# A change to a kernel

A Trainium2 kernel in raw Bass. Each change is traced through the code before it is run; then its result is given, and at the end why.

## The inputs

From the reference program:

~~~python
D_MODEL = 1024
BATCH = 1
SEQ = 256
DEPTH = 1
GRID_W = 64
CTX_LEN = 256
N_MIXERS = 3
MIX_SHORTCONV = 0
MIX_HYENA = 1
MIX_ATTN = 2
CONV_W = 3
EPS = 1e-6
HY_ORDER = 2
HY_EMB = 33
HY_BANDS = (HY_EMB - 1) // 2
HY_FILTER_HIDDEN = 64
HY_FAST_DECAY = 0.3
HY_SLOW_DECAY = 1.5
HY_TARGET = 1e-2
HEAD_DIM = 128
N_Q_HEADS = D_MODEL // HEAD_DIM
N_KV_HEADS = 2
Q_PER_KV = N_Q_HEADS // N_KV_HEADS
AXIS_DIM = HEAD_DIM // 2
ROPE_THETA = 10000.0
Q_BLOCK = 128
N_EXPERTS = 16
EC_CAPACITY_FACTOR = 2
D_EXPERT = D_MODEL
POOL_WIDTH = D_MODEL // 2
POOL_WINDOWS = (2, 4, 8, 16)
POOL_GROUPS = len(POOL_WINDOWS)
POOL_GROUP_DIM = POOL_WIDTH // POOL_GROUPS
HEAD_DIM_2 = 64
ATTN_WIDTH = D_MODEL - POOL_WIDTH
ATTN_HEADS = ATTN_WIDTH // HEAD_DIM_2
MIX_WIDTH = POOL_WIDTH + ATTN_WIDTH
MOBA_BLOCK = 256
MOBA_TOPK = 3
Q_CHUNK = 128
MEM_LEN = 256
XATTN_HEADS = 4
XATTN_HEAD_DIM = D_MODEL // XATTN_HEADS
D_FF = 2816
CONV_WIDTH = 3
_drawn_inputs = setup_inputs
def setup_inputs(seed=0):
    out = dict(first_inputs(seed))
    for name, value in second_inputs(seed + 1).items():
        if name != "x":
            out[name + "_2"] = value
    return out
def setup_inputs(seed=0):
    import zlib
    import numpy as np
    out = dict(_drawn_inputs(seed))
    spreads = {}
    factors = {'ada_b': 3.322,
     'norm_g': 3.599,
     'q_norm_g_2': 5.714,
     'k_norm_g_2': 5.043,
     'norm_xattn_g_2': 5.977,
     'norm_mem_g_2': 4.188,
     'xq_norm_g_2': 5.873,
     'xk_norm_g_2': 6.696,
     'conv_b_2': 64.0,
     'pool_scale_2': 8.0,
     'norm_ffn_g_2': 8.0}
    for name, (base, spread) in spreads.items():
        noise = np.random.default_rng([zlib.crc32(name.encode()), seed]).standard_normal(out[name].shape)
        drawn = base * np.exp(spread * noise) if base else spread * noise
        out[name] = jnp.asarray(drawn.astype(out[name].dtype))
    for name, factor in factors.items():
        out[name] = (out[name] * factor).astype(out[name].dtype)
    return out
~~~

## The kernel

This version passes the check below. Parts that the changes do not touch are left out, as marked.

~~~python
from contextlib import ExitStack
import concourse.bass as bass
from concourse import mybir
F32 = mybir.dt.float32
F32R = mybir.dt.float32r
ACT = mybir.ActivationFunctionType
ALU = mybir.AluOpType
AX = mybir.AxisListType.X
P = 128
D = 1024
T = 256
KC = D // P
TT = T // P
EPS = 1e-6
RING = 3
N_EXPERTS = 16
CAP = 2 * T // N_EXPERTS
# ... lines 18 to 20 left out
HEADS, HD = 8, 64
# ... lines 22 to 26 left out
for _name, _n in (("c", KC), ("ada_b", 6 * KC), ("norm_g", 2 * KC), ("sc_conv", 3 * KC), ("norm_mem_g", KC),
                  ("router", KC * N_EXPERTS), ("norm_mix_g", KC), ("pool_scale", PG), ("q_norm_g", 1),
                  ("k_norm_g", 1), ("norm_xattn_g", KC), ("xq_norm_g", 2), ("xk_norm_g", 2), ("norm_ffn_g", KC),
                  ("conv_w", 3 * 2 * FC), ("conv_b", 2 * FC)):
# ... lines 31 to 35 left out
for _name, _n in (("ident", P), ("iota", CAP), ("rot", P), ("headmean", P), ("cos", T), ("sin", T),
                  ("causal", 3 * P), ("invcnt", PG * PAD)):
# ... lines 38 to 40 left out
BLOCKS = ["shift1", "scale1", "sc_b", "sc_c", "sc_v", "gate1", "sc_out", "shift2", "scale2", "gate2"]
MOE0 = len(BLOCKS)
# ... lines 43 to 46 left out
for _i, _name in enumerate(POST):
    SLOT[_name] = 1 + _i % 2
# ... lines 49 to 55 stand in the diff
    _at += _n
ADA = ["shift1", "scale1", "gate1", "shift2", "scale2", "gate2"]
LAST_FILL = {"sc_b": FILL["conv_b"] + 3, "sc_c": FILL["conv_c"] + 3, "sc_v": FILL["conv_v"] + 3,
             "sc_out": FILL["conv_out"] + 3, "in_uq": FILL["u"] + 1, "in_kv": FILL["v"] + 1,
             "mix_out": FILL["mix_out"] + 3, "xq": FILL["xq"] + 3, "xo": FILL["xo"] + 3}
# ... lines 61 to 81 stand in the diff
            return ctx.enter_context(nc.sbuf_tensor(name, shape, F32))
        def bank(name):
            return ctx.enter_context(nc.psum_tensor(name, [P, 512], F32))
        def sem(name):
            return ctx.enter_context(nc.semaphore(name))
        def overlay(*specs):
            with ExitStack() as place:
                return [place.enter_context(nc.sbuf_tensor(name, shape, F32R)) for name, shape in specs]
        ring, ffn_hi, ffn_lo = [], [], []
        y_hi, piece_hi, piece_lo, x_lo = overlay(("y_hi", [P, KC, T]), ("piece_hi", [P, STAGES, 512]),
                                                 ("piece_lo", [P, STAGES, 512]), ("x_lo", [P, KC, T]))
# ... lines 93 to 97 left out
        lat = sb("lat", [P, KC, T])
# ... lines 99 to 112 stand in the diff
        rstd = sb("rstd", [P, T])
# ... lines 114 to 121 left out
        mod = sb("mod", [P, 6 * KC])
        gain1 = sb("gain1", [P, KC])
# ... lines 124 to 129 left out
        def chunks(ap, n):
            return ap.rearrange("p (k t) -> p k t", k=n)
        x_rows = chunks(region_c[:, :], TT)
        mem_rows = chunks(region_b[:, 2304:4352], TT)
# ... lines 134 to 143 stand in the diff
        xs_e = chunks(region_c[:, 0:256], KC)
# ... lines 145 to 173 left out
        acc = [bank(f"acc{b}") for b in range(4)]
        misc = [bank(f"misc{b}") for b in range(4)]
        def vcol(name, i=0, n=None):
            at, size = VEC[name]
            return vec[:, at + i:at + (size if n is None else i + n)]
# ... lines 179 to 181 left out
        ident = table("ident")
        router = vcol("router").rearrange("p (k e) -> p k e", k=KC)
        s_vec, s_tab, s_x, s_mem, s_poolw = (sem(n) for n in ("vec_in", "tab_in", "x_in", "mem_in", "poolw_in"))
        landed = [sem(f"ring_landed{i}") for i in range(RING)]
        acc_done = [sem(f"acc_done{b}") for b in range(4)]
        acc_free = [sem(f"acc_free{b}") for b in range(4)]
        ones_set = sem("ones_set")
        silu_c_ready = sem("silu_c_ready")
        sq_ready, sq_used = sem("sq_ready"), sem("sq_used")
        mean_ready, mean_free = sem("mean_ready"), sem("mean_free")
        lat_ready = [sem(f"norm_in_ready{n}") for n in range(6)]
        h_scaled = sem("h_scaled")
        h_ready = [sem(f"h_ready{n}") for n in range(6)]
        ada_done, ada_rows_ready, ada_t_done, ada_read = (
            sem(n) for n in ("ada_rows_done", "ada_rows_ready", "ada_t_done", "ada_read"))
        cv_zeroed, conv_ready = (sem(n) for n in ("cv_zeroed", "conv_ready"))
        piece_hi_ready, piece_lo_ready, pieces_used = sem("piece_hi_ready"), sem("piece_lo_ready"), sem("pieces_used")
# ... lines 199 to 202 left out
        def block_wait(eng, name):
            eng.wait_ge(landed[SLOT[name]], 16 * LOADS[name])
# ... lines 205 to 210 left out
        def block_slot(name):
            return ring[SLOT[name]][:, :, :]
        def piece_used(eng, q):
            if PIECES[q][5] is None:
                eng.wait_ge(pieces_used, sum(p[5] is None for p in PIECES[:q + 1]))
            else:
                fill_done(eng, PIECES[q][5])
# ... lines 218 to 224 stand in the diff
        def fill_free(eng, n):
            if n >= 4:
                eng.wait_ge(acc_free[n % 4], n // 4)
        logits_done, exp_done, aff_ready, afft_done, slot_t_ready, slot_done = (
            sem(n) for n in ("logits_done", "aff_exp_done", "aff_ready", "aff_t_done", "slot_t_ready", "slot_done"))
# ... lines 230 to 237 stand in the diff
            sem(n) for n in ("gate_done", "up_done", "silu_ready", "hid_ready", "hid_t_done", "hid_t_ready",
                             "down_done", "ys_rows_ready"))
        scate_ready, scat_free = sem("scatter_e_ready"), sem("scatter_e_free")
# ... lines 241 to 257 left out
        x_hi_ready, x_lo_ready = sem("x_hi_ready"), sem("x_lo_ready")
# ... lines 259 to 274 left out
        def _(sp):
            def load_block(name):
                if name in BLOCKS[RING:]:
                    block_done(sp, BLOCKS[BLOCKS.index(name) - RING])
                elif name in POST[:2]:
                    sp.wait_ge((gate_done, up_done)[POST.index(name)], N_EXPERTS)
                elif name in POST:
                    block_done(sp, POST[POST.index(name) - 2])
# ... lines 283 to 293 stand in the diff
                sp.dma_start(ring[(MOE0 + j) % RING][:, :, :], wblock(w[0, 0])).then_inc(landed[(MOE0 + j) % RING], 16)
# ... lines 295 to 328 left out
        def _(pool):
            nc.gpsimd.memset(ones_d[:, :], 1.0 / D).then_inc(ones_set, 1)
            nc.gpsimd.memset(ones_x[:, :], 1.0 / XHD).then_inc(ones_set, 1)
            nc.gpsimd.memset(eps[:, :], EPS).then_inc(ones_set, 1)
# ... lines 333 to 338 stand in the diff
# ... lines 339 to 368 left out
        def _(pe):
            mm = nc.tensor.matmul
            def transpose_rows(rows, first):
                for f in range(4):
                    n = first + f
                    fill_free(pe, n)
                    for c in range(2):
                        for i in range(TT):
                            k = 2 * f + c
                            last = nc.tensor.transpose(acc[n % 4][:, c * T + i * P:c * T + (i + 1) * P],
                                                       rows[:, i, k * P:(k + 1) * P], ident)
                    last.then_inc(acc_done[n % 4], 1)
            def norm_mean(n_norm):
                if n_norm:
                    pe.wait_ge(mean_free, n_norm)
                for f in range(4):
                    pe.wait_ge(sq_ready, 4 * n_norm + f + 1)
                    for c in range(2):
                        last = mm(misc[0][:, 0:T], ones_d[:, :], sq[:, f % 2, c * T:(c + 1) * T],
                                  start=(f == 0 and c == 0), stop=(f == 3 and c == 1))
                    last.then_inc(sq_used, 1)
# ... lines 390 to 395 left out
            def ada_block(name, j):
                block_wait(pe, name)
                if j >= 2:
                    pe.wait_ge(ada_rows_ready, j - 1)
                rows_product(misc[1 + 2 * (j % 2)], block_slot(name),
                             lambda k: silu_c[:, k:k + 1].to_broadcast([P, CAP])).then_inc(ada_done, 1)
            def ada_columns(j):
                pe.wait_ge(ada_rows_ready, j + 1)
                if j:
                    pe.wait_ge(ada_read, j)
# ... lines 406 to 422 stand in the diff
                    last = mm(out, lhs, rhs, start=start and i == 0, stop=stop and i == 2, skip_group_check=True)
# ... lines 424 to 431 stand in the diff
# ... lines 432 to 478 left out
            ada_block("shift1", 0)
# ... lines 480 to 511 stand in the diff
                for c in range(4):
# ... lines 513 to 557 stand in the diff
                    for k in range(KC):
                        last = mm(misc[0][:, 0:T], kv_w[:, k, :], mem_n[:, k, :], start=(k == 0), stop=(k == KC - 1))
                else:
                    for i in range(TT):
                        for k in range(KC):
# ... lines 563 to 568 stand in the diff
                last.then_inc(hidt_done, 1)
# ... lines 570 to 575 stand in the diff
                    for j in range(4):
                        g = slice(CAP * j, CAP * (j + 1))
                        last = mm(acc[j][:, c * T:(c + 1) * T], ys_rows[g, c * P:(c + 1) * P], scat_e[g, :],
# ... lines 579 to 586 stand in the diff
# ... lines 587 to 596 left out
            def qk_mean_rot(j):
                pe.wait_ge(qkg_ready, j + 1)
                if j >= 2:
                    pe.wait_ge(qk_read, j - 1)
# ... lines 601 to 607 stand in the diff
            split_fill("u", 1)
# ... lines 609 to 662 left out
            def x_mean(x):
                pe.wait_ge(xsq_ready, x + 1)
                if x:
                    pe.wait_ge(xstd_ready, x)
                for c in range(2):
                    last = mm(misc[0][:, 0:T], ones_x[:, :], sq[:, x % 2, c * T:(c + 1) * T], start=(c == 0), stop=(c == 1))
                last.then_inc(xmean_done, 1)
# ... lines 670 to 688 left out
            def x_weigh(x):
# ... lines 690 to 692 left out
                for c in range(2):
                    for j in range(TT):
                        at = x * XHD + c * P
                        last = mm(misc[1][:, c * T:(c + 1) * T], v_mem[:, j, at:at + P], xprob_t[:, x % 2, j * T:(j + 1) * T],
# ... lines 697 to 703 stand in the diff
# ... lines 704 to 717 left out
            def ffn_up_step(s, par):
                first = isinstance(s, int) and s == 0
                if not isinstance(s, int) or s >= 2:
                    pe.wait_ge(conv2_done, s - 1)
                for g in range(2):
# ... lines 723 to 729 stand in the diff
# ... lines 730 to 755 left out
        def _(act):
            A = nc.scalar.activation
            act.dma_start(tab[:, :], io["tables"]).then_inc(s_tab, 16)
            def squares(n_norm, src, before={}):
                for f in range(4):
                    if f in before:
                        before[f]()
                    act.wait_ge(lat_ready[n_norm], f + 1)
                    m = 4 * n_norm + f
                    if m >= 2:
                        act.wait_ge(sq_used, m - 1)
                    A(sq[:, f % 2, :], src[:, 2 * f:2 * f + 2, :], ACT.Square).then_inc(sq_ready, 1)
            def deviation(n_norm):
                act.wait_ge(sq_used, 4 * (n_norm + 1))
                A(std[:, n_norm % 2, :], misc[0][:, 0:T], ACT.Sqrt, bias=eps[:, :]).then_inc(mean_free, 1)
            def piece_high(q, n=1):
                for q in range(q, q + n):
                    if q % 4 == 0:
# ... lines 774 to 780 stand in the diff
                for k in range(KC):
                    act.wait_ge(h_ready[n_norm], k + 1)
                    A(x_hi[:, k, :], h[:, k, :], ACT.Copy).then_inc(x_hi_ready, 1)
# ... lines 784 to 788 left out
            def ada_copy(j):
                act.wait_ge(ada_done, j + 1)
                if j >= 2:
                    act.wait_ge(ada_t_done, j - 1)
                A(ada_rows[:, j % 2, :], misc[1 + 2 * (j % 2)][:, 0:256], ACT.Copy).then_inc(ada_rows_ready, 1)
            ada_copy(0)
# ... lines 795 to 826 stand in the diff
                  accum_out=stat[:, 2 + i:3 + i]).then_inc(exp_done, 1)
# ... lines 828 to 846 stand in the diff
                act.wait_ge(hidt_done, e + 1)
# ... lines 848 to 854 stand in the diff
                if x >= 2:
                    act.wait_ge(kmean_done, x - 1)
                A(sq[:, x % 2, :], k_mem[:, 2 * x:2 * x + 2, :], ACT.Square).then_inc(ksq_ready, 1)
# ... lines 858 to 1014 left out
        def _(ve):
# ... lines 1016 to 1021 left out
            def norm(n_norm, src, dst, gain, scaled, base=0):
                ve.wait_ge(mean_free, n_norm + 1)
                then(V.reciprocal(rstd[:, :], std[:, n_norm % 2, :]))
                for k in range(KC):
                    V.scalar_tensor_tensor(out=dst[:, k, :], in0=src[:, k, :], scalar=gain[:, k:k + 1], in1=rstd[:, :],
                                           op0=ALU.mult, op1=ALU.mult).then_inc(scaled, 1)
# ... lines 1028 to 1042 stand in the diff
            def inverse_deviation(n_norm):
                ve.wait_ge(mean_free, n_norm + 1)
                then(V.reciprocal(rstd[:, :], std[:, n_norm % 2, :]))
            def ada_read_block(j):
                ve.wait_ge(ada_t_done, j + 1)
                first_copy = misc[2][:, 0:256].rearrange("p (c j s) -> p j c s", c=2, j=4)[:, :, :, 0]
                V.tensor_tensor(mod[:, j * KC:(j + 1) * KC].rearrange("p (j c) -> p j c", c=2), first_copy,
                                vcol("ada_b", j * KC, KC).rearrange("p (j c) -> p j c", c=2), ALU.add) \
                    .then_inc(ada_read, 1)
                ve.wait_ge(ada_read, j + 1)
# ... lines 1053 to 1062 left out
            ada_read_block(0)
# ... lines 1064 to 1080 stand in the diff
                                gate_c[:, pair, :], ALU.mult).then_inc(acc_free[n % 4], 1)
                ve.wait_ge(acc_free[n % 4], n // 4 + 1)
# ... lines 1083 to 1086 left out
                for w in (1, 2):
                    for k in range(2 * f, 2 * f + 2):
                        ins = V.scalar_tensor_tensor(out=conv[:, k, :], in0=cv[:, k, w:w + T], scalar=cw[:, w, k:k + 1],
                                                     in1=conv[:, k, :], op0=ALU.mult, op1=ALU.add)
# ... lines 1091 to 1098 stand in the diff
                    k = 2 * f + c
# ... lines 1100 to 1104 left out
                V.engine_nop().then_inc(lat_ready[N2], 1)
            ada_read_block(3)
            ada_read_block(4)
# ... lines 1108 to 1114 stand in the diff
            ve.wait_ge(exp_done, 2)
            then(V.reciprocal(stat[:, 6:8], stat[:, 2:4]))
            for i in range(TT):
# ... lines 1118 to 1123 stand in the diff
# ... lines 1124 to 1126 left out
# ... lines 1127 to 1134 stand in the diff
                                       ALU.is_equal)
            last.then_inc(sel_ready, 1)
            ve.wait_ge(sel_ready, 1)
            def gate_pair(p):
# ... lines 1139 to 1149 left out
            for k in range(1, KC, 2):
# ... lines 1151 to 1168 stand in the diff
                else:
                    V.tensor_copy(v_mem[:, :, bass.ds((e - N_EXPERTS // 2) * P, P)],
# ... lines 1171 to 1178 stand in the diff
                for c in range(2):
                    k = 2 * x + c
                    V.scalar_tensor_tensor(out=k_mem[:, k, :], in0=k_mem[:, k, :], scalar=vcol("xk_norm_g", c, 1),
# ... lines 1182 to 1188 stand in the diff
                ins = V.scalar_tensor_tensor(out=lat[:, k, :], in0=acc[k // 2][:, (k % 2) * T:(k % 2 + 1) * T],
                                             scalar=mod[:, 5 * KC + k:5 * KC + k + 1], in1=lat[:, k, :],
                                             op0=ALU.mult, op1=ALU.add)
# ... lines 1192 to 1198 stand in the diff
                return ap[:, None, :].to_broadcast([P, 2, T])
            for j in range(4):
                dst = (q_rot, k_rot)[j // 2][:, 2 * (j % 2):2 * (j % 2) + 2, :]
# ... lines 1202 to 1260 left out
            def add_to_lat(name, ready, before={}):
                for f in range(4):
# ... lines 1263 to 1266 left out
                    V.tensor_tensor(lat[:, 2 * f:2 * f + 2, :], acc[n % 4][:, :].rearrange("p (c t) -> p c t", c=2),
                                    lat[:, 2 * f:2 * f + 2, :], ALU.add).then_inc(ready, 1)
                ve.wait_ge(ready, 4)
            piece_low(PIECE["xq", 0], 2)
# ... lines 1271 to 1277 stand in the diff
                ve.wait_ge(xscore_done, x + 1)
# ... lines 1279 to 1328 left out
            for b in range(4):
# ... lines 1330 to 1336 stand in the diff
            ffn_low(1, 1, 1)
# ... lines 1338 to 1392 left out
        base, j = m // HD * HD, m % HD
# ... lines 1394 to 1429 left out
    feeds, io = {}, {}
# ... lines 1431 to 1433 left out
        io[name] = nc.dram_tensor(f"in_{name}", v.shape, F32, kind="ExternalInput").ap()
# ... lines 1435 to 1438 left out
~~~

## The check

Each version is built for the chip and then run in the instruction-level simulator with its race detector on. The run must end, and the outputs must be finite and agree with the reference within bounds. A version can fail by a data race, a semaphore race, a deadlock, NaN or inf, wrong values, a read of memory that it has not written, or a refusal by the build. The simulator fills memory that was never written with NaN and refuses most reads of bytes that still belong to an earlier tile.

## Change 1, to the kernel above

~~~diff
--- before.py
+++ after.py
@@ -49,7 +49,7 @@
     LOADS[_name] = len(range(SLOT[_name], MOE0 + 3 * N_EXPERTS, RING)) + _i // 2 + 1
 FILL = {}
 _at = 0
-for _name, _n in (("x_t", 4), ("mem_t", 4), ("conv_b", 4), ("conv_c", 4), ("conv_v", 4), ("conv_out", 4),
+for _name, _n in (("x_t", 4), ("conv_b", 4), ("conv_c", 4), ("conv_v", 4), ("conv_out", 4), ("mem_t", 4),
                   ("h2_rows", 4), ("gather", 8), ("q", 2), ("k", 2), ("u", 2), ("v", 2), ("pool", 2),
                   ("mix_out", 4), ("xq", 4), ("xo", 4), ("rows", 4)):
     FILL[_name] = _at
@@ -61,21 +61,23 @@
 STAGES = 4
 MIX_STEP = (1, 2, 3, 4, 5, 7, 9, 11)
 PIECES, PIECE = [], {}
-for _name, _f in ([("q", 0), ("q", 1), ("k", 0), ("u", 0), ("u", 1), ("k", 1), ("v", 0), ("v", 1)] +
+for _name, _f in ([(_n, _f) for _n in ("conv_b", "conv_c", "conv_v", "conv_out") for _f in range(4)] +
+                  [("q", 0), ("q", 1), ("k", 0), ("u", 0), ("u", 1), ("k", 1), ("v", 0), ("v", 1)] +
                   [("mix_out", _k) for _k in range(KC)] + [("xq", _f) for _f in range(4)] + [("xo", _k) for _k in range(KC)]):
     PIECE[_name, _f] = len(PIECES)
     if _name in ("mix_out", "xo"):
         for _i in range(2):
             PIECES.append((_name, _f, 1, 512 * _i, 512, FILL[_name] + 2 * _i + 1 if _f == KC - 1 else None))
         continue
-    _block, _c0 = {"u": ("in_uq", 0), "q": ("in_uq", 4), "k": ("in_kv", 0), "v": ("in_kv", 4), "xq": ("xq", 0)}[_name]
+    _block, _c0 = {"conv_b": ("sc_b", 0), "conv_c": ("sc_c", 0), "conv_v": ("sc_v", 0), "conv_out": ("sc_out", 0), "u": ("in_uq", 0), "q": ("in_uq", 4), "k": ("in_kv", 0), "v": ("in_kv", 4), "xq": ("xq", 0)}[_name]
     for _i in range(4):
         _done = FILL[_name] + _f if _i == 3 else None
         if _name == "v":
             PIECES.append((_block, 2 * _i, 2, P * _c0 + 256 * _f, 256, _done))
         else:
             PIECES.append((_block, 4 * (_i % 2), 4, P * (_c0 + 2 * _f + _i // 2), P, _done))
-N1, NMEM, N2, NMIX, NXATT, NFFN = range(6)
+POST_PIECES = PIECE["q", 0]
+N1, N2, NMEM, NMIX, NXATT, NFFN = range(6)
 def program(nc, io):
     with ExitStack() as ctx:
         def sb(name, shape):
@@ -99,14 +101,19 @@
         h = sb("h", [P, KC, T])
         (x_hi,) = overlay(("x_hi", [P, KC, T]))
         mem_n = sb("mem_n", [P, KC, T])
+        (early_hi,) = overlay(("early_piece_hi", [P, STAGES, 512]))
+        (gather_lo,) = overlay(("h2_rows_lo", [P, TT, D]))
         k_mem = sb("k_mem", [P, KC, T])
+        (early_lo,) = overlay(("early_piece_lo", [P, STAGES, 512]))
         v_mem = sb("v_mem", [P, TT, D])
         act_hi, act_lo = overlay(("act_hi", [P, 2, T]), ("act_lo", [P, 2, T]))
         kv_w = sb("kv_w", [P, KC, P])
         region_a = sb("region_a", [P, 4096])
         region_b = sb("region_b", [P, 4352])
         (y_lo,) = overlay(("y_lo", [P, KC, T]))
+        (gather_hi,) = overlay(("h2_rows_hi", [P, TT, D]))
         region_c = sb("region_c", [P, 2048])
+        (sel_r,) = overlay(("sel", [P, 1024]))
         region_s = sb("region_s", [P, 2048])
         sq = sb("sq", [P, 2, 512])
         std = sb("std", [P, 2, T])
@@ -134,10 +141,9 @@
         gate_b = chunks(region_a[:, 0:2048], KC)
         gate_c = chunks(region_a[:, 2048:4096], KC)
         cv = chunks(region_b[:, 0:KC * (T + 2)], KC)
-        conv = chunks(region_c[:, :], KC)
-        sel = region_s[:, 0:1024].rearrange("p (i e s) -> p i e s", i=TT, s=CAP)
+        conv = h
+        sel = sel_r[:, :].rearrange("p (i e s) -> p i e s", i=TT, s=CAP)
         sel_g = region_s[:, 1024:2048].rearrange("p (b i e j s) -> p b i e j s", b=2, i=TT, e=2, j=4)
-        h2_rows = chunks(region_c[:, :], TT)
         ada_rows = chunks(region_s[:, 0:512], 2)
         xs = chunks(region_a[:, :], KC)
         scatter = region_b[:, 0:N_EXPERTS * T].rearrange("p (e t) -> p e t", e=N_EXPERTS)
@@ -218,7 +224,8 @@
         def piece_raw(q):
             name, k, nk, n, cols, _ = PIECES[q]
             return block_slot(name)[:, k:k + nk, n:n + cols]
-        def piece_of(parts, q):
+        def piece_part(part, q):
+            parts = ((early_hi, early_lo), (piece_hi, piece_lo))[q >= POST_PIECES][part]
             return parts[:, q % STAGES, :].rearrange("p (k n) -> p k n", k=PIECES[q][2])
         def fill_done(eng, n):
             eng.wait_ge(acc_done[n % 4], n // 4 + 1)
@@ -230,8 +237,7 @@
         negmax_r = sem("router_negmax")
         sel_ready, selg_ready, rows_ready, xs_ready, scat_t_done, scat_ready = (
             sem(n) for n in ("sel_ready", "sel_g_ready", "h2_rows_ready", "xs_ready", "scatter_t_done", "scatter_ready"))
-        logits_read = sem("logits_read")
-        slot_read = sem("slot_read")
+        rows_hi = sem("h2_rows_hi_ready")
         y_zeroed = sem("y_zeroed")
         xs_free, xse_ready = sem("xs_e_free"), sem("xs_e_ready")
         gate_done, up_done, silu_ready, hid_ready, hidt_done, hidt_ready, down_done, ysr_ready = (
@@ -283,11 +289,10 @@
                 sp.dma_start(block_slot(name), wblock(stream[name])).then_inc(landed[SLOT[name]], 16)
             sp.dma_start(x_rows, io["x"][0].rearrange("(i p) d -> p i d", p=P)).then_inc(s_x, 16)
             sp.dma_start(vec[:, :], io["vectors"]).then_inc(s_vec, 16)
-            for name in BLOCKS[:2]:
+            for name in BLOCKS:
                 load_block(name)
-            sp.dma_start(mem_rows, io["mem"][0].rearrange("(i p) d -> p i d", p=P)).then_inc(s_mem, 16)
-            for name in BLOCKS[2:]:
-                load_block(name)
+                if name == "sc_c":
+                    sp.dma_start(mem_rows, io["mem"][0].rearrange("(i p) d -> p i d", p=P)).then_inc(s_mem, 16)
             experts = (io["moe_w_gate"], io["moe_w_up"], io["moe_w_down"])
             for j, w in enumerate(experts):
                 block_done(sp, BLOCKS[MOE0 + j - RING])
@@ -333,6 +338,7 @@
             nc.gpsimd.memset(cv[:, :, 0:1], 0.0).then_inc(cv_zeroed, 1)
             nc.gpsimd.memset(cv[:, :, T + 1:T + 2], 0.0).then_inc(cv_zeroed, 1)
             xkv = io["w_xkv"][0]
+            block_wait(pool, "sc_b")
             pool.dma_start(pool_w[:, :, :], io["pool_w"][0].rearrange("g c n -> c g n")).then_inc(s_poolw, 16)
             pool.dma_start(kv_w[:, :, :], wblock(xkv[:, 0:P])).then_inc(kvw_in, 16)
             with pool.Fori(1, N_EXPERTS) as e:
@@ -406,17 +412,6 @@
                 for c in range(2):
                     last = nc.tensor.transpose(misc[2][:, c * P:(c + 1) * P], ada_rows[:, j % 2, c * P:(c + 1) * P], ident)
                 last.then_inc(ada_t_done, 1)
-            def dense_fill(slot_ap, src, n, cols):
-                fill_free(pe, n)
-                for ci, c in enumerate(cols):
-                    for k in range(KC):
-                        last = mm(acc[n % 4][:, ci * T:(ci + 1) * T], slot_ap[:, k, c * P:(c + 1) * P], src[:, k, :],
-                                  start=(k == 0), stop=(k == KC - 1))
-                last.then_inc(acc_done[n % 4], 1)
-            def dense(name, src, first, order=range(4)):
-                block_wait(pe, name)
-                for j, f in enumerate(order):
-                    dense_fill(block_slot(name), src, first + j, (2 * f, 2 * f + 1))
             def split_mm(out, w, x, start, stop, swap=False):
                 for i, (a, b) in enumerate(((0, 0), (0, 1), (1, 0))):
                     lhs, rhs = (x[b], w[a]) if swap else (w[a], x[b])
@@ -424,8 +419,8 @@
                 return last
             def parts(q):
                 pe.wait_ge(piece_lo_ready, q + 1)
-                return piece_of(piece_hi, q), piece_of(piece_lo, q)
-            def split_fill(name, f, x_base=None, between=None):
+                return piece_part(0, q), piece_part(1, q)
+            def split_fill(name, f, x_base=None, between=None, x_lo=x_lo):
                 n = FILL[name] + f
                 if name != "xq":
                     fill_free(pe, n)
@@ -480,32 +475,28 @@
             ada_block("scale1", 1)
             ada_columns(0)
             ada_columns(1)
-            pe.wait_ge(s_mem, 16)
-            transpose_rows(mem_rows, FILL["mem_t"])
-            pe.wait_ge(h_ready[N1], KC)
-            dense("sc_b", h, FILL["conv_b"])
-            norm_mean(NMEM)
-            dense("sc_c", h, FILL["conv_c"])
-            dense("sc_v", h, FILL["conv_v"])
+            for name in ("conv_b", "conv_c", "conv_v"):
+                for f in range(4):
+                    split_fill(name, f, 0 if name == "conv_b" and f == 0 else None, x_lo=y_lo)
             ada_block("gate1", 2)
-            pe.wait_ge(conv_ready, KC)
             ada_columns(2)
-            dense("sc_out", conv, FILL["conv_out"])
-            ada_block("shift2", 3)
+            for f in range(4):
+                if f == 3:
+                    ada_block("shift2", 3)
+                split_fill("conv_out", f, None if f else KC, x_lo=y_lo)
             ada_block("scale2", 4)
             norm_mean(N2)
             ada_columns(3)
             ada_columns(4)
-            ada_block("gate2", 5)
-            ada_columns(5)
+            pe.wait_ge(s_mem, 16)
+            transpose_rows(mem_rows, FILL["mem_t"])
             pe.wait_ge(h_ready[N2], KC)
-            pe.wait_ge(ada_read, 6)
             for i in range(TT):
                 for k in range(KC):
                     last = mm(misc[3][:, i * N_EXPERTS:(i + 1) * N_EXPERTS], h[:, k, i * P:(i + 1) * P],
                               router[:, k, :], start=(k == 0), stop=(k == KC - 1))
             last.then_inc(logits_done, 1)
-            for f in range(4):
+            def h2_transposes(f):
                 n = FILL["h2_rows"] + f
                 fill_free(pe, n)
                 i = f // 2
@@ -513,45 +504,58 @@
                     k = 4 * (f % 2) + c
                     last = nc.tensor.transpose(acc[n % 4][:, c * P:(c + 1) * P], h[:, k, i * P:(i + 1) * P], ident)
                 last.then_inc(acc_done[n % 4], 1)
+            h2_transposes(0)
+            h2_transposes(1)
             pe.wait_ge(aff_ready, 1)
             for i in range(TT):
                 last = nc.tensor.transpose(misc[2][0:N_EXPERTS, i * P:(i + 1) * P], aff[:, i, :], ident)
             last.then_inc(afft_done, 1)
+            h2_transposes(2)
+            h2_transposes(3)
+            pe.wait_ge(exp_done, 2)
+            ada_block("gate2", 5)
             pe.wait_ge(slot_t_ready, 1)
+            pe.wait_ge(ada_rows_ready, 6)
             for i in range(TT):
                 last = nc.tensor.transpose(misc[3][:, i * N_EXPERTS:(i + 1) * N_EXPERTS],
                                            slot_t[:, i * P:(i + 1) * P], ident[0:N_EXPERTS, 0:N_EXPERTS])
             last.then_inc(slot_done, 1)
+            ada_columns(5)
             pe.wait_ge(sel_ready, 1)
             pe.wait_ge(rows_ready, 4)
             for k in range(KC):
                 n = FILL["gather"] + k
                 fill_free(pe, n)
                 for i in range(TT):
-                    last = mm(acc[n % 4][:, :], h2_rows[:, i, k * P:(k + 1) * P],
-                              sel[:, i, :, :].rearrange("p e s -> p (e s)"), start=(i == 0), stop=(i == TT - 1))
+                    for j, rows in enumerate((gather_hi, gather_lo)):
+                        last = mm(acc[n % 4][:, :], rows[:, i, k * P:(k + 1) * P],
+                                  sel[:, i, :, :].rearrange("p e s -> p (e s)"), start=(i == 0 and j == 0),
+                                  stop=(i == TT - 1 and j == 1))
                 last.then_inc(acc_done[n % 4], 1)
-            for p in range(N_EXPERTS // 2):
-                pe.wait_ge(selg_ready, p + 1)
-                if p >= 2:
-                    pe.wait_ge(scat_ready, p - 1)
-                for j in range(2):
-                    for i in range(TT):
-                        last = nc.tensor.transpose(
-                            misc[2 + p % 2][:, j * T + i * P:j * T + (i + 1) * P],
-                            sel_g[:, p % 2, i, j, :, :].rearrange("p j s -> p (j s)"), ident)
-                last.then_inc(scat_t_done, 1)
-            pe.wait_ge(scat_ready, N_EXPERTS // 2)
-            nc.tensor.nop().then_inc(scat_free, 1)
-            pe.wait_ge(y_zeroed, 4)
-            def expert(e, values):
-                gate_w, up_w, down_w = (ring[(MOE0 + j) % RING] for j in range(3))
-                uses = [(MOE0 + j) // RING + 1 for j in range(3)]
+            def scatter_matrices():
+                pe.wait_ge(ysr_ready, 1)
+                for p in range(N_EXPERTS // 2):
+                    pe.wait_ge(selg_ready, p + 1)
+                    if p >= 2:
+                        pe.wait_ge(scat_ready, p - 1)
+                    for j in range(2):
+                        for i in range(TT):
+                            last = nc.tensor.transpose(
+                                misc[2 + p % 2][:, j * T + i * P:j * T + (i + 1) * P],
+                                sel_g[:, p % 2, i, j, :, :].rearrange("p j s -> p (j s)"), ident)
+                    last.then_inc(scat_t_done, 1)
+                pe.wait_ge(scat_ready, N_EXPERTS // 2)
+                nc.tensor.nop().then_inc(scat_free, 1)
+                pe.wait_ge(y_zeroed, 4)
+            gate_w, up_w, down_w = (ring[(MOE0 + j) % RING] for j in range(3))
+            uses = [(MOE0 + j) // RING + 1 for j in range(3)]
+            def expert_in(e):
                 pe.wait_ge(xse_ready, e + 1)
                 pe.wait_ge(landed[MOE0 % RING], e * 16 + 16 * uses[0])
                 rows_product(misc[0], gate_w, lambda k: xs_e[:, k, :]).then_inc(gate_done, 1)
                 pe.wait_ge(landed[(MOE0 + 1) % RING], e * 16 + 16 * uses[1])
                 rows_product(misc[1], up_w, lambda k: xs_e[:, k, :]).then_inc(up_done, 1)
+            def keys_values(e, values):
                 pe.wait_ge(kvw_in, e * 16 + 16)
                 pe.wait_ge(silu_ready, e + 1)
                 if not values:
@@ -563,6 +567,7 @@
                             last = mm(misc[0][:, i * P:(i + 1) * P], mem_n[:, k, i * P:(i + 1) * P], kv_w[:, k, :],
                                       start=(k == 0), stop=(k == KC - 1))
                 last.then_inc(kvw_used, 1)
+            def expert_down(e):
                 pe.wait_ge(hid_ready, e + 1)
                 for c in range(2):
                     last = nc.tensor.transpose(misc[2][:, c * P:(c + 1) * P], hid[:, c * P:(c + 1) * P], ident)
@@ -570,6 +575,7 @@
                 pe.wait_ge(hidt_ready, e + 1)
                 pe.wait_ge(landed[(MOE0 + 2) % RING], e * 16 + 16 * uses[2])
                 rows_product(misc[3], down_w, lambda k: hid_t[:, k % 2, k // 2, :]).then_inc(down_done, 1)
+            def expert_add(e):
                 pe.wait_ge(ysr_ready, e + 1)
                 pe.wait_ge(scate_ready, e + 1)
                 for c in range(2):
@@ -579,8 +585,19 @@
                                   start=False, stop=False, skip_group_check=True)
                 last.then_inc(scat_free, 1)
                 pe.wait_ge(kv_read, e + 1)
+            def expert(e, values):
+                expert_in(e)
+                keys_values(e, values)
+                expert_down(e)
+                expert_add(e)
+            expert_in(0)
+            expert_down(0)
+            norm_mean(NMEM)
+            scatter_matrices()
             pe.wait_ge(h_ready[NMEM], KC)
-            with pe.Fori(0, N_EXPERTS // 2) as e:
+            keys_values(0, False)
+            expert_add(0)
+            with pe.Fori(1, N_EXPERTS // 2) as e:
                 expert(e, False)
             for x in range(XHEADS):
                 pe.wait_ge(ksq_ready, x + 1)
@@ -601,7 +618,7 @@
                     pe.wait_ge(qk_std, j - 1)
                 mm(misc[2 * (j % 2)][:, :], headmean, sq[:, j % 2, :], start=True, stop=True)
                 mm(misc[2 * (j % 2) + 1][:, :], rot, qk_gs[j % 2], start=True, stop=True).then_inc(qk_prep, 1)
-            split_fill("q", 0, 0)
+            split_fill("q", 0, 2 * KC)
             split_fill("q", 1, between=lambda: qk_mean_rot(0))
             split_fill("k", 0, between=lambda: qk_mean_rot(1))
             split_fill("u", 0, between=lambda: qk_mean_rot(2))
@@ -697,7 +714,7 @@
                                   start=(j == 0), stop=(j == TT - 1))
                 last.then_inc(xpv_done, 1)
             for x in range(XHEADS):
-                split_fill("xq", x, None if x else KC, (lambda: x_mean(x - 1)) if x else None)
+                split_fill("xq", x, None if x else 3 * KC, (lambda: x_mean(x - 1)) if x else None)
             x_scores(0)
             x_mean(XHEADS - 1)
             for x in range(XHEADS + 3):
@@ -723,7 +740,7 @@
                     pe.wait_ge(w_lo[g], s + 1)
                     for k in range(KC):
                         if first and g == 0:
-                            pe.wait_ge(x_lo_ready, 2 * KC + k + 1)
+                            pe.wait_ge(x_lo_ready, 4 * KC + k + 1)
                         n = slice(k * P, (k + 1) * P)
                         last = split_mm(misc[par][:, g * T:(g + 1) * T], (ffn_hi[par][:, g, n], ffn_lo[par][:, g, n]),
                                         (x_hi[:, k, :], x_lo[:, k, :]), k == 0, k == KC - 1)
@@ -774,7 +791,7 @@
                         block_wait(act, PIECES[q][0])
                     if q >= STAGES:
                         piece_used(act, q - STAGES)
-                    A(piece_of(piece_hi, q), piece_raw(q), ACT.Copy).then_inc(piece_hi_ready, 1)
+                    A(piece_part(0, q), piece_raw(q), ACT.Copy).then_inc(piece_hi_ready, 1)
             def load_table(function):
                 A(spare[:, :], eps[:, :], function)
             def input_high(n_norm):
@@ -795,32 +812,33 @@
             ada_copy(1)
             for k in range(KC):
                 act.wait_ge(h_scaled, k + 1)
-                A(h[:, k, :], h[:, k, :], ACT.Identity, bias=mod[:, k:k + 1]).then_inc(h_ready[N1], 1)
+                A(x_hi[:, k, :], h[:, k, :], ACT.Identity, bias=mod[:, k:k + 1])
+                A(h[:, k, :], h[:, k, :], ACT.Identity, bias=mod[:, k:k + 1]).then_inc(x_hi_ready, 1)
+            piece_high(PIECE["conv_b", 0], 4)
+            for f in range(12):
+                piece_high(PIECE["conv_b", 0] + 4 * (f + 1), 4)
+                if f < 8:
+                    n = FILL["conv_b"] + f
+                    fill_done(act, n)
+                    A((gate_b, gate_c)[f // 4][:, 2 * (f % 4):2 * (f % 4) + 2, :], acc[n % 4][:, :], ACT.Copy) \
+                        .then_inc(acc_free[n % 4], 1)
+            ada_copy(2)
+            fill_done(act, FILL["conv_v"] + 3)
             for f in range(4):
-                n = FILL["mem_t"] + f
-                fill_done(act, n)
-                A(mem_n[:, 2 * f:2 * f + 2, :], acc[n % 4][:, :], ACT.Copy).then_inc(acc_free[n % 4], 1)
-            for name, dst in (("conv_b", gate_b), ("conv_c", gate_c)):
-                for f in range(4):
-                    n = FILL[name] + f
-                    fill_done(act, n)
-                    A(dst[:, 2 * f:2 * f + 2, :], acc[n % 4][:, :], ACT.Copy).then_inc(acc_free[n % 4], 1)
-                    if name == "conv_b":
-                        act.wait_ge(acc_free[(FILL["mem_t"] + f) % 4], (FILL["mem_t"] + f) // 4 + 1)
-                        if f >= 2:
-                            act.wait_ge(sq_used, 4 * NMEM + f - 1)
-                        A(sq[:, f % 2, :], mem_n[:, 2 * f:2 * f + 2, :], ACT.Square).then_inc(sq_ready, 1)
-                if name == "conv_b":
-                    deviation(NMEM)
-            ada_copy(2)
-            squares(N2, lat)
-            ada_copy(3)
+                act.wait_ge(conv_ready, 2 * f + 2)
+                A(x_hi[:, 2 * f:2 * f + 2, :], conv[:, 2 * f:2 * f + 2, :], ACT.Copy).then_inc(x_hi_ready, 2)
+            piece_high(PIECE["conv_out", 1], 8)
+            squares(N2, lat, {1: lambda: piece_high(PIECE["conv_out", 3], 4), 2: lambda: ada_copy(3)})
             ada_copy(4)
             deviation(N2)
             for k in range(KC):
                 act.wait_ge(h_scaled, KC + k + 1)
                 A(h[:, k, :], h[:, k, :], ACT.Identity, bias=mod[:, 3 * KC + k:3 * KC + k + 1]).then_inc(h_ready[N2], 1)
-            ada_copy(5)
+            for f in range(4):
+                n = FILL["mem_t"] + f
+                fill_done(act, n)
+                A(mem_n[:, 2 * f:2 * f + 2, :], acc[n % 4][:, :], ACT.Copy).then_inc(acc_free[n % 4], 1)
+            load_table(ACT.Exp)
             act.wait_ge(negmax_r, 1)
             for i in range(TT):
                 A(aff_e[:, i, :], misc[3][:, i * N_EXPERTS:(i + 1) * N_EXPERTS], ACT.Exp, bias=stat[:, i:i + 1],
@@ -828,19 +846,12 @@
             for f in range(4):
                 n = FILL["h2_rows"] + f
                 fill_done(act, n)
-                A(h2_rows[:, f // 2, (f % 2) * 512:(f % 2 + 1) * 512], acc[n % 4][:, :], ACT.Copy) \
-                    .then_inc(acc_free[n % 4], 1)
-            for f in range(4):
-                n = FILL["h2_rows"] + f
-                act.wait_ge(acc_free[n % 4], n // 4 + 1)
-            nc.scalar.nop().then_inc(rows_ready, 4)
+                A(gather_hi[:, f // 2, (f % 2) * 512:(f % 2 + 1) * 512], acc[n % 4][:, :], ACT.Copy).then_inc(rows_hi, 1)
+            ada_copy(5)
             for k in range(0, KC, 2):
                 n = FILL["gather"] + k
                 fill_done(act, n)
                 A(xs[:, k, :], acc[n % 4][:, :], ACT.Copy).then_inc(acc_free[n % 4], 1)
-            for p in range(N_EXPERTS // 2):
-                act.wait_ge(scat_t_done, p + 1)
-                A(scatter[:, 2 * p:2 * p + 2, :], misc[2 + p % 2][:, :], ACT.Copy).then_inc(scat_ready, 1)
             def expert(e):
                 act.wait_ge(gate_done, e + 1)
                 A(silu_g, misc[0][:, 0:256], ACT.Silu).then_inc(silu_ready, 1)
@@ -848,7 +859,17 @@
                 A(hid_t, misc[2][:, 0:256].rearrange("p (c j s) -> p c j s", c=2, j=4), ACT.Copy).then_inc(hidt_ready, 1)
                 act.wait_ge(down_done, e + 1)
                 A(ys_rows, misc[3][:, 0:256], ACT.Copy).then_inc(ysr_ready, 1)
-            with act.Fori(0, N_EXPERTS // 2) as e:
+            load_table(ACT.Silu)
+            expert(0)
+            for f in range(4):
+                act.wait_ge(acc_free[(FILL["mem_t"] + f) % 4], (FILL["mem_t"] + f) // 4 + 1)
+            nc.scalar.nop().then_inc(lat_ready[NMEM], 4)
+            squares(NMEM, mem_n)
+            deviation(NMEM)
+            for p in range(N_EXPERTS // 2):
+                act.wait_ge(scat_t_done, p + 1)
+                A(scatter[:, 2 * p:2 * p + 2, :], misc[2 + p % 2][:, :], ACT.Copy).then_inc(scat_ready, 1)
+            with act.Fori(1, N_EXPERTS // 2) as e:
                 expert(e)
             for x in range(XHEADS):
                 act.wait_ge(kv_read, 2 * x + 2)
@@ -1028,15 +1049,15 @@
             def piece_low(q, n=1):
                 for q in range(q, q + n):
                     ve.wait_ge(piece_hi_ready, q + 1)
-                    V.tensor_tensor(piece_of(piece_lo, q), piece_raw(q), piece_of(piece_hi, q), ALU.subtract) \
+                    V.tensor_tensor(piece_part(1, q), piece_raw(q), piece_part(0, q), ALU.subtract) \
                         .then_inc(piece_lo_ready, 1)
-            def split_norm(n_norm, gain, base):
+            def split_norm(n_norm, gain, base, x_lo=x_lo, scaled=None):
                 def x_low(k):
                     ve.wait_ge(x_hi_ready, base + k + 1)
                     V.tensor_tensor(x_lo[:, k, :], h[:, k, :], x_hi[:, k, :], ALU.subtract).then_inc(x_lo_ready, 1)
                 for k in range(KC):
                     V.scalar_tensor_tensor(out=h[:, k, :], in0=lat[:, k, :], scalar=gain[:, k:k + 1], in1=rstd[:, :],
-                                           op0=ALU.mult, op1=ALU.mult).then_inc(h_ready[n_norm], 1)
+                                           op0=ALU.mult, op1=ALU.mult).then_inc(scaled or h_ready[n_norm], 1)
                     if k:
                         x_low(k - 1)
                 x_low(KC - 1)
@@ -1064,17 +1085,14 @@
             ada_read_block(1)
             then(V.scalar_tensor_tensor(out=gain1[:, :], in0=mod[:, KC:2 * KC], scalar=1.0, in1=vcol("norm_g", 0, KC),
                                         op0=ALU.add, op1=ALU.mult))
-            for k in range(KC):
-                V.scalar_tensor_tensor(out=h[:, k, :], in0=lat[:, k, :], scalar=gain1[:, k:k + 1], in1=rstd[:, :],
-                                       op0=ALU.mult, op1=ALU.mult).then_inc(h_scaled, 1)
-            ve.wait_ge(h_scaled, KC)
-            norm(NMEM, mem_n, mem_n, vcol("norm_mem_g"), h_ready[NMEM])
+            split_norm(N1, gain1, 0, y_lo, h_scaled)
+            piece_low(PIECE["conv_b", 0], 4 * 9)
             ve.wait_ge(cv_zeroed, 2)
             cw = vcol("sc_conv").rearrange("p (w k) -> p w k", w=3)
-            ve.wait_ge(s_mem, 16)
             for f in range(4):
                 n = FILL["conv_v"] + f
                 pair = slice(2 * f, 2 * f + 2)
+                piece_low(PIECE["conv_v", 0] + 4 * (f + 1), 4)
                 ve.wait_ge(acc_free[(FILL["conv_c"] + f) % 4], (FILL["conv_c"] + f) // 4 + 1)
                 fill_done(ve, n)
                 V.tensor_tensor(cv[:, pair, 1:T + 1], acc[n % 4][:, :].rearrange("p (c t) -> p c t", c=2),
@@ -1091,8 +1109,15 @@
                         if k % 2:
                             then(ins)
                 V.tensor_tensor(conv[:, pair, :], conv[:, pair, :], gate_b[:, pair, :], ALU.mult).then_inc(conv_ready, 2)
+            for f in range(4):
+                pair = slice(2 * f, 2 * f + 2)
+                ve.wait_ge(x_hi_ready, KC + 2 * f + 2)
+                V.tensor_tensor(y_lo[:, pair, :], conv[:, pair, :], x_hi[:, pair, :], ALU.subtract).then_inc(x_lo_ready, 2)
+            piece_low(PIECE["conv_out", 1], 4)
             ada_read_block(2)
             for f in range(4):
+                if f < 2:
+                    piece_low(PIECE["conv_out", f + 2], 4)
                 n = FILL["conv_out"] + f
                 fill_done(ve, n)
                 for c in range(2):
@@ -1108,7 +1133,6 @@
             then(V.scalar_tensor_tensor(out=gain2[:, :], in0=mod[:, 4 * KC:5 * KC], scalar=1.0, in1=vcol("norm_g", KC, KC),
                                         op0=ALU.add, op1=ALU.mult))
             norm(N2, lat, h, gain2, h_scaled)
-            ada_read_block(5)
             ve.wait_ge(logits_done, 1)
             then(V.tensor_reduce(stat[:, 4:6], misc[3][:, 0:TT * N_EXPERTS].rearrange("p (i e) -> p i e", i=TT), AX, ALU.max))
             V.tensor_scalar(stat[:, 0:2], stat[:, 4:6], -1.0, None, ALU.mult).then_inc(negmax_r, 1)
@@ -1118,6 +1142,13 @@
                 last = V.tensor_scalar(aff[:, i, :], aff_e[:, i, :], stat[:, 6 + i:7 + i], None, ALU.mult)
             last.then_inc(aff_ready, 1)
             V.memset(ones_r, 1.0)
+            def rows_low(f):
+                n = FILL["h2_rows"] + f
+                cols = slice((f % 2) * 512, (f % 2 + 1) * 512)
+                ve.wait_ge(rows_hi, f + 1)
+                V.tensor_tensor(gather_lo[:, f // 2, cols], acc[n % 4][:, :], gather_hi[:, f // 2, cols],
+                                ALU.subtract).then_inc(acc_free[n % 4], 1)
+                return n
             ve.wait_ge(afft_done, 1)
             then(V.tensor_copy(top_work[:, :], misc[2][0:N_EXPERTS, 0:T]))
             for r in range(CAP // 8):
@@ -1127,8 +1158,13 @@
             then(V.tensor_tensor_scan(count[:, :], ones_r[:, :], chosen[:, :], 0.0, ALU.mult, ALU.add))
             then(V.tensor_tensor(slot_t[:, :], count[:, :], chosen[:, :], ALU.mult))
             V.tensor_scalar(slot_t[:, :], slot_t[:, :], -1.0, None, ALU.add).then_inc(slot_t_ready, 1)
+            for f in range(4):
+                n = rows_low(f)
+                ve.wait_ge(acc_free[n % 4], n // 4 + 1)
+                V.engine_nop().then_inc(rows_ready, 1)
             ve.wait_ge(slot_done, 1)
             then(V.tensor_copy(slot[:, :, :], misc[3][:, 0:TT * N_EXPERTS].rearrange("p (i e) -> p i e", i=TT)))
+            ada_read_block(5)
             iota = table("iota")[:, None, :].to_broadcast([P, N_EXPERTS, CAP])
             for i in range(TT):
                 last = V.tensor_tensor(sel[:, i, :, :], iota, slot[:, i, :, None].to_broadcast([P, N_EXPERTS, CAP]),
@@ -1151,18 +1187,15 @@
                 n = FILL["gather"] + k
                 fill_done(ve, n)
                 V.tensor_copy(xs[:, k, :], acc[n % 4][:, :]).then_inc(acc_free[n % 4], 1)
-            for p in range(2, N_EXPERTS // 2):
-                gate_pair(p)
             for b in range(4):
                 n = FILL["gather"] + 4 + b
                 ve.wait_ge(acc_free[n % 4], n // 4 + 1)
-            for b in range(4):
-                V.memset(acc[b][:, :], 0.0).then_inc(y_zeroed, 1)
-            def expert(e, values):
+            def expert_in(e):
                 V.tensor_copy(xs_e[:, :, :], xs[:, :, bass.ds(e * CAP, CAP)]).then_inc(xse_ready, 1)
                 ve.wait_ge(silu_ready, e + 1)
                 ve.wait_ge(up_done, e + 1)
                 V.tensor_tensor(hid, silu_g, misc[1][:, 0:256], ALU.mult).then_inc(hid_ready, 1)
+            def expert_out(e, values):
                 ve.wait_ge(kvw_used, e + 1)
                 if not values:
                     V.tensor_copy(k_mem[:, bass.ds(e, 1), :], misc[0][:, None, 0:T]).then_inc(kv_read, 1)
@@ -1171,8 +1204,16 @@
                                   misc[0][:, 0:T].rearrange("p (i n) -> p i n", i=TT)).then_inc(kv_read, 1)
                 ve.wait_ge(scat_free, e + 1)
                 V.tensor_copy(scat_e[:, None, :], scatter[:, bass.ds(e, 1), :]).then_inc(scate_ready, 1)
-            with ve.Fori(0, N_EXPERTS // 2) as e:
-                expert(e, False)
+            expert_in(0)
+            norm(NMEM, mem_n, mem_n, vcol("norm_mem_g"), h_ready[NMEM])
+            for p in range(2, N_EXPERTS // 2):
+                gate_pair(p)
+            for b in range(4):
+                V.memset(acc[b][:, :], 0.0).then_inc(y_zeroed, 1)
+            expert_out(0, False)
+            with ve.Fori(1, N_EXPERTS // 2) as e:
+                expert_in(e)
+                expert_out(e, False)
             for x in range(XHEADS):
                 ve.wait_ge(kmean_read, x + 1)
                 then(V.reciprocal(rstd[:, :], std[:, x % 2, :]))
@@ -1182,7 +1223,8 @@
                                            in1=rstd[:, :], op0=ALU.mult, op1=ALU.mult).then_inc(k_ready, 1)
                 ve.wait_ge(k_ready, 2 * x + 2)
             with ve.Fori(N_EXPERTS // 2, N_EXPERTS) as e:
-                expert(e, True)
+                expert_in(e)
+                expert_out(e, True)
             piece_low(PIECE["q", 0], 4)
             ve.wait_ge(scat_free, N_EXPERTS + 1)
             for k in range(KC):
@@ -1192,7 +1234,7 @@
                 if k % 2:
                     ins.then_inc(lat_ready[NMIX], 1)
             inverse_deviation(NMIX)
-            split_norm(NMIX, vcol("norm_mix_g"), 0)
+            split_norm(NMIX, vcol("norm_mix_g"), 2 * KC)
             piece_low(PIECE["q", 1], 4)
             piece_low(PIECE["k", 0], 4)
             def two(ap):
@@ -1271,7 +1313,7 @@
             add_to_lat("mix_out", lat_ready[NXATT], {2: lambda: piece_low(PIECE["xq", 0] + 2, 1)})
             piece_low(PIECE["xq", 0] + 3, 1)
             inverse_deviation(NXATT)
-            split_norm(NXATT, vcol("norm_xattn_g"), KC)
+            split_norm(NXATT, vcol("norm_xattn_g"), 3 * KC)
             piece_low(PIECE["xq", 1], 4)
             def x_max(x):
                 at = 4 * (x % 2)
@@ -1330,7 +1372,7 @@
                 V.memset(acc[b][:, :], 0.0).then_inc(ffn_zeroed, 1)
             inverse_deviation(NFFN)
             ffn_low(0, 0, 0)
-            split_norm(NFFN, vcol("norm_ffn_g"), 2 * KC)
+            split_norm(NFFN, vcol("norm_ffn_g"), 4 * KC)
             ffn_low(0, 0, 1)
             ffn_low(0, 0, 2)
             ffn_low(1, 1, 0)
~~~

### Trace

1. The diff, in order.
- FILL: `mem_t` moves behind `conv_out`. Fills are now x_t 0-3, conv_b 4-7, conv_c 8-11, conv_v 12-15, conv_out 16-19, mem_t 20-23, h2_rows 24-27, gather 28-35.
- PIECES: 16 conv fills of 4 pieces go first, so `POST_PIECES` is 64. Norm numbers become N2=1, NMEM=2.
- Overlays: `early_hi` and `gather_lo` under `k_mem`, `early_lo` under `v_mem`, `gather_hi` (and the old `y_lo`) under `region_c`, `sel_r` under `region_s`. `conv` becomes `h`.
- Semaphores: `logits_read` and `slot_read` go, `rows_hi` comes.
- SP: the `mem` load follows `sc_c`. Pool: a wait for `sc_b` is added.
- PE: conv products are split; mem transposes, gate2 and the scatter matrices move; expert 0 is peeled.
- ACT and VectorE: matching reorderings. The x bases become 2, 3 and 4 times KC.

2. Space and aliasing. Each overlay is released before the next buffer is taken. `early_hi` is 4*512 = 2048 words, `gather_lo` 2*1024 = 2048 and `k_mem` 8*256 = 2048. `early_lo` equals `v_mem` in the same way. `gather_hi` equals `region_c`, and `sel_r` takes 1024 of 2048. Nothing grows. `x_hi` lies under `mem_n`, and `y_lo` under `region_c`.

3. Does the N1 split input clobber anything live? `y_lo` covers `x_rows`, whose transposes fed `lat` before the norm. ACT waits `h_scaled` k+1, writes `x_hi` from h, then h in place with `then_inc(x_hi_ready, 1)`. The increment sits on the second instruction; the Trainium skill (PSUM page) calls ScalarE's queue strict FIFO and says engine-attached updates fire on completion. `x_low(k)` waits `x_hi_ready` k+1. PE reads only `x_hi` and `y_lo`, never this h. Closed.

4. Does the piece pipeline block? ACT writes index 0, then at trip f index f+1, waiting for the use of fill f, and frees fill f for f<8. VectorE makes low parts of indices 0..8 in one run (`4 * 9`). At trip f=0 ACT needs fill 0 used, and VectorE supplies its low parts. At f=8, index 9 waits for fill index 8, n=12, which needs `acc_free[0]` at 3: x_t, conv_b, conv_c. VectorE supplied the first of these and ACT has supplied the other two. VectorE's low part of 9 comes in its own f=0 before it waits for fill 12. At f=11, index 12 (conv_out 0) follows fill 15. No cycle.

5. Is writing `conv` over `h` safe? The last low part waits `x_hi_ready` 8, and VectorE is the writer afterwards. The convolution's first lines are left out, but the printed later taps run on VectorE. ACT waits `fill_done(act, FILL["conv_v"] + 3)` before overwriting `x_hi`, then `conv_ready` 2f+2. VectorE waits `x_hi_ready` 8+2f+2 before writing `y_lo`, so both operands are free of conv_v readers. Its read of its own conv result is ordered through ACT's wait on `conv_ready`.

6. conv_out. PE fill 16 wants `x_lo_ready` from base 8; N1 gave 8 and conv gives 2 four times. VectorE makes the low part of conv_out 1 before its loop, 2 at f=0 and 3 at f=1. ACT makes high parts of 1 and 2, then enters `squares(N2)`. Its f=0 needs `lat_ready` 1, which VectorE gives after fill 16. Before f=1 it makes high part 3, needing fill 18 consumed; the low part of 2 came at VectorE f=0. Could VectorE f=1 and ACT f=1 block each other? VectorE needs the high part of 3, which ACT issues before `act.wait_ge(lat_ready[n_norm], f + 1)`. At f=2 ACT first does `ada_copy(3)`, whose block PE issues before conv_out 3. Then `sq_used` 5 comes from norm_mean(N2), after conv_out 3. Closed.

7. Memory rows. `mem_rows` is region_b 2304:4352 and `cv` ends at 8*258 = 2064: disjoint, so the removed `s_mem` wait on VectorE protected none of these words. PE waits `s_mem` before the transposes. Fill 20 needs `acc_free[0]` at 5: x_t, b, c, v, out. ACT's write into `mem_n` over `x_hi` waits for fill 20, issued after all conv_out matmuls; matmuls complete in program order.

8. misc[3] and misc[2] around the router. Logits go to misc[3] after `h_ready[N2]`, behind ACT's `ada_copy(3)`. `ada_block("gate2", 5)` rewrites misc[3] after `exp_done` 2; VectorE's max precedes `negmax_r`. The slot transpose waits `ada_rows_ready` 6, so the copy has read misc[3]. `ada_columns(5)` rewrites misc[2] after `slot_t_ready`, which follows the `top_work` copy. `sel` overlaps `ada_rows`, but is written after `ada_read_block(5)`, hence after `ada_t_done` 6. Whether the router's scratch lies in region_s stands in left-out lines.

9. Gather operands. ACT writes `gather_hi` and increments `rows_hi`; VectorE waits f+1, reads the same bank and alone increments `acc_free`, to 7. ACT and VectorE never touch that bank together. `rows_ready` reaches 4 only after those waits. `early_hi` under `gather_lo` was last read by conv_out 3. Both matmul operands are now F32R, and high plus low goes into one group of four with start only at i=0, j=0. The subtract has one PSUM input. Legal.

10. Peeled expert 0. `xs_e` is in region_c over `gather_hi`; VectorE waited for gather fills 32-35 to be copied, so no matmul reads those rows. misc[0]: gate product, ACT silu, then norm_mean(NMEM). `expert_down` waits `hid_ready`, which follows `silu_ready`, so misc[0] is free. Scatter transposes into misc[2] and misc[3] wait `ysr_ready` 1, after both copies. keys_values reuses misc[0] after `h_ready[NMEM]` 8, beyond ACT's `deviation(NMEM)`.

11. Any deadlock there? ACT: expert 0, squares, deviation, scatter copies. VectorE: expert_in 0, norm, gate pairs 2-7, memset, expert_out 0. PE: in, down, mean, scatter, keys, add. At p=2 PE needs `selg_ready` 3, given after a norm that needs only ACT's deviation. `mean_free` reaches 3 there. `scat_free` is 1 from the nop following `scat_ready` 8; expert_add(0) makes it 2, which trip e=1 wants. Loops start at 1 and waits use e+1. `k_mem` is first written after gather has finished with `gather_lo`.
Do `hid`, `ys_rows` or `silu_g` lie over `sel` or `sel_g`, now still live? Their lines are left out.

12. `lat_ready[NMEM]` gets 4 from a nop behind waits for `acc_free` 6, which come from ACT's own `mem_n` copies. The sequencer nop is safe because it stands behind those waits. `std[0]` was last read by norm N1.

13. Later counts. `x_hi_ready` is 16 at NMIX, matching base 2*KC; then 24 and 32 match. Piece 64 waits for piece 60 and stays aligned modulo 4. Landed counts are unchanged, since block order on SP is unchanged.

14. Weighing. No printed wait lacks its increment and no buffer is reused early. The riskiest new access is `gather_lo` and `early_hi` under `k_mem`, closed by VectorE's waits on `acc_free` for gather fills 32-35 before `expert_out(0, False)`. What remains is hidden placement of scratch in region_s. The forecast is a pass.

Verdict before the run: it passes the check (chance of passing: 82 in 100).

### Result

The version passed the check.

## Why change 1 passed

A near version deadlocked:

~~~text
DeadlockException: Deadlock detected!
simulate(): machine quiescent with 52 timeline(s) still parked — deadlock:
  core 0 I-1241: parked on SemWait { wait: SyncWait { sync_type: semaphore, id: 142, ant_name: Some("piece_lo_ready"), wait_mode: sem_ge_imm, wait_value: Some(63), wait_reg: None }, receive_overhead_ns: 29 }
  core 0 I-1259: parked on 
~~~

From that version to this one:

~~~diff
--- before.py
+++ after.py
@@ -829,6 +829,5 @@
                 A(x_hi[:, 2 * f:2 * f + 2, :], conv[:, 2 * f:2 * f + 2, :], ACT.Copy).then_inc(x_hi_ready, 2)
             piece_high(PIECE["conv_out", 1], 8)
-            squares(N2, lat, {1: lambda: piece_high(PIECE["conv_out", 3], 2), 2: lambda: (
-                piece_high(PIECE["conv_out", 3] + 2, 2), ada_copy(3))})
+            squares(N2, lat, {1: lambda: piece_high(PIECE["conv_out", 3], 4), 2: lambda: ada_copy(3)})
             ada_copy(4)
             deviation(N2)
~~~

The tightest place is the last fill of `conv_out`, where ACT and VectorE wait on each other in turn. At its f=1 VectorE runs `piece_low(PIECE["conv_out", f + 2], 4)`, pieces 60 to 63, before it consumes fill 17 and raises `lat_ready[N2]` to 2. ACT must therefore issue all four high parts before `act.wait_ge(lat_ready[n_norm], f + 1)` at f=1. The line `squares(N2, lat, {1: lambda: piece_high(PIECE["conv_out", 3], 4), 2: lambda: ada_copy(3)})` does so.

The near version issued pieces 60 and 61 there and left 62 and 63 to f=2. ACT then waits for `lat_ready[N2]` 2, and VectorE waits for `piece_hi_ready` 63 before it can give that. PE waits for `piece_lo_ready` 63, the low part of piece 62. The message prints that last wait, very likely PE's in `parts`; the other two follow from the code, since the message is cut off.

The four early high parts need only fill 18 finished. Its low parts come at VectorE's f=0, and its bank was freed after `conv_v`, so they add no cycle. The deciding rule comes from the code: each queue takes its waits in order, and `before[f]()` stands in front of the wait.

The trace in hindsight. Step 6 decided it: it asked whether VectorE f=1 and ACT f=1 could block each other and closed the question with the high part of index 3 issued before ACT's wait. The near version breaks exactly that order. The recount of fills, pieces, `acc_free`, `sq_used` and `x_hi_ready` agrees. Steps 5, 8 and 11 touched left-out lines: the first lines of the convolution, and where the router's scratch and `hid`, `ys_rows` and `silu_g` lie. The pass settles these for the checker only; the chip was not run.

To carry over. When a producer's work is handed out between the waits of another loop, check for each trip that every piece the consumer needs before it signals that trip is issued before the producer's wait for that signal.
